# A change to a kernel

A Trainium2 kernel in raw Bass. Each change is traced through the code before it is run; then its result is given, and at the end why.

## The inputs

From the reference program:

~~~python
D_MODEL = 1024
BATCH = 1
SEQ = 128
DEPTH = 2
DEC_BATCH = 1
DEC_SEQ = 512
PAST_LEN = 128
GRID_W = 64
N_EVEN = (DEPTH + 1) // 2
N_ODD = DEPTH // 2
NORM_EPS = 1e-6
GDN_HEADS = 4
GDN_DK = 128
GDN_DV = 128
GDN_CONV_W = 5
GDN_CHUNK = 64
HY_CH = 512
HY_ORDER = 2
HY_CONV_W = 3
HY_EMB = 33
HY_BANDS = (HY_EMB - 1) // 2
HY_FILTER_HIDDEN = 64
HY_DECAY_TARGET = 1e-2
HY_SHORT_DECAY_PCT = 0.3
HY_LONG_DECAY_PCT = 1.5
GQA_HEADS = 4
GQA_KV_HEADS = 2
GQA_HEAD_DIM = 128
MLA_HEADS = 4
MLA_Q_RANK = 256
MLA_KV_RANK = 128
MLA_NOPE_DIM = 128
MLA_ROPE_DIM = 64
MLA_V_DIM = 128
ROPE_THETA = 10000.0
Q_BLOCK = 128
GDN_QK_W = GDN_HEADS * GDN_DK
GDN_W = GDN_HEADS * GDN_DV
EVEN_SPLITS = (GDN_QK_W, GDN_QK_W, GDN_W, 2 * GDN_HEADS, 2 * GDN_HEADS, GDN_W, HY_CH, HY_CH, HY_CH, HY_CH)
EVEN_IN = sum(EVEN_SPLITS)
EVEN_MIX = GDN_W + HY_CH
GQA_W = GQA_HEADS * GQA_HEAD_DIM
GQA_KV_W = GQA_KV_HEADS * GQA_HEAD_DIM
MLA_W = MLA_HEADS * MLA_V_DIM
ODD_IN = sum(ODD_SPLITS)
~~~

The reference program's inputs, by name, type and shape:

~~~text
x_prompt: float32 [1, 128, 1024]
x_sample: float32 [1, 512, 1024]
state_gdn_fwd: float32 [1, 1, 4, 128, 128]
state_gdn_bwd: float32 [1, 1, 4, 128, 128]
cache_gqa_k: float32 [1, 1, 128, 2, 128]
cache_gqa_v: float32 [1, 1, 128, 2, 128]
cache_mla_ckv: float32 [1, 1, 128, 128]
cache_mla_kpe: float32 [1, 1, 128, 64]
c: float32 [1, 1024]
c_ctx: float32 [1024]
mod_w: float32 [2, 1024, 3072]
mod_b: float32 [2, 3072]
pre_norm_g: float32 [2, 1024]
post_norm_g: float32 [2, 1024]
even_in_w: float32 [1, 1024, 4112]
gdn_conv_w: float32 [1, 5, 1536]
gdn_a_log: float32 [1, 2, 4]
gdn_dt_bias: float32 [1, 2, 4]
gdn_norm_g: float32 [1, 128]
hyena_conv_w: float32 [1, 3, 1536]
hyena_conv_b: float32 [1, 1536]
hyena_ffn_w1: float32 [1, 33, 64]
hyena_ffn_b1: float32 [1, 64]
hyena_ffn_w2: float32 [1, 64, 64]
hyena_ffn_b2: float32 [1, 64]
hyena_ffn_w3: float32 [1, 64, 2048]
hyena_sin_freq: float32 [1, 2, 64]
hyena_bias: float32 [1, 2, 512]
even_out_w: float32 [1, 1024, 1024]
odd_in_w: float32 [1, 1024, 2496]
gqa_q_norm_g: float32 [1, 128]
gqa_k_norm_g: float32 [1, 128]
mla_q_norm_g: float32 [1, 256]
mla_q_up: float32 [1, 256, 768]
mla_kv_norm_g: float32 [1, 128]
mla_kv_up: float32 [1, 128, 1024]
odd_out_w: float32 [1, 1024, 1024]
~~~

## The kernel

This version passes the check below. Parts that the changes do not touch are left out, as marked.

~~~python
import math
from contextlib import ExitStack
import numpy as np
import concourse.bass as bass
from concourse import mybir
F32 = mybir.dt.float32
I32 = mybir.dt.int32
ALU = mybir.AluOpType
ACT = mybir.ActivationFunctionType
AXX = mybir.AxisListType.X
P = 128
D = 1024
KD = D // P
LS, LP = 512, 128
NT = (LS + LP) // P
TS = LS // P
TP = TS
TOK = LS + LP
# ... lines 19 to 24 left out
RQ, RKV, ROPE = 256, 128, 64
WC = 256
# ... lines 27 to 31 left out
LEVELS = [16, 32, 64]
# ... lines 33 to 44 left out
FILLS = [("film", 2), ("vectors", 2), ("film2", 2), ("filt0", 2 * NT), row((0, 0)), ("filt1", 2 * NT),
         col((0, 0)), row((0, 1)), row((0, 2))] \
    + SPEC_PAIRS[0:2] + [col((0, 1)), col((0, 2)), row((0, 3))] + SPEC_PAIRS[2:4] + [col((0, 3)), row((0, 4))] \
    + SPEC_PAIRS[4:6] + [col((0, 4)), row((0, 5))] + SPEC_PAIRS[6:7] + [col((0, 5)), row((0, 6))] \
    + SPEC_PAIRS[7:9] + [col((0, 6)), row((0, 7))] + SPEC_PAIRS[9:10] + [col((0, 7))] \
    + [("hT0", 2 * NT)] + with_two("hv0", 0) + with_two("hv1", 2) + with_two("hx10", 4) + [("tr_hv", NT)] \
    + with_two("hx11", 6) + with_two("hx20", 8) \
    + [("tr_hx", NT), ("fft0", 10), ("hx21", 3), ("hg0", 3), ("fft0_back", 5), ("ab", 1), ("fft1", 10), ("hg1", 3),
       ("in_q0", 3), ("fft1_back", 5)] + with_two("in_q1", 10) + [
         ("in_k0", 3), ("cumsum", 1), ("tr_q", NT), ("in_k1", 3), ("in_v0", 3), ("tr_k", NT),
         ("sums01", 4), ("in_v1", 3), ("back", 2 * NT), ("keys01", 4), ("sums23", 4), ("in_z1", 3), ("sums4", 2),
         ("tr_v", NT),
         ("inv0", CHAINS[0]), ("inv0_0", 3 * CHAINS[0]), ("keys2", 2), ("inv0_1", 3 * CHAINS[0]), ("keys3", 2),
         ("inv0_2", 3 * CHAINS[0]), ("keys4", 2), ("in_z0", 3),
         ("inv1", CHAINS[1]), ("inv1_0", 3 * CHAINS[1]), ("inv1_1", 3 * CHAINS[1]), ("inv1_2", 3 * CHAINS[1]),
         ("scan", 10 * NT),
# ... lines 61 to 68 stand in the diff
    start, at = {}, 0
    for name, n in fills:
        start[name] = at
# ... lines 72 to 80 stand in the diff
        n = {"s": 5, "t": 5, "p": 1}[kind] if UNITS[u][0] == "sample" else 1
        table[u] = dict(table[u] or {}, **{kind: at})
        at += n
        if kind == "p" and u in GATE_UNITS:
            table[u]["g"] = at
            at += 2
    return table
def inverse_fills(start):
    sums = {0: start["sums01"], 1: start["sums01"] + 2, 2: start["sums23"], 3: start["sums23"] + 2,
            4: start["sums4"]}
    keys = {0: start["keys01"], 1: start["keys01"] + 2, 2: start["keys2"], 3: start["keys3"], 4: start["keys4"]}
    groups = []
    for n, tiles in enumerate(GROUPS):
        groups.append({"tiles": tiles, "chains": [(t, d) for t in tiles for d in range(2)], "T1": start[f"inv{n}"],
                       "levels": [start[f"inv{n}_{l}"] for l in range(len(LEVELS))]})
    return groups, sums, keys
SCAN = [TP, 0, 1, 2, 3]
NORM_ORDER = [TP, 1, 2, 0, 3]
def constants():
# ... lines 100 to 120 left out
    for name, n in (("", LS), ("_p", LP)):
        order = times if n == LS else np.arange(n)
# ... lines 123 to 130 left out
        out["k_pos" + name] = np.ascontiguousarray(
            np.concatenate([tt, np.cos(f * wpos), -np.sin(f * wpos)], axis=-1).astype(f32)[order].T)
        deltas = np.abs(np.linspace(math.log(1e-2) / 1.5, math.log(1e-2) / 0.3, CH, dtype=f32))
        out["k_window" + name] = np.exp(-tt * deltas[None, :]).astype(f32)[order]
    pos = np.arange(LS)
    parts = []
    for width in (128, ROPE):
# ... lines 138 to 148 left out
def program(nc, a, out, consts):
    start = fill_starts(FILLS)
    ctx = ExitStack()
    with ctx:
        def sb(name, shape, dt=F32):
            return ctx.enter_context(nc.sbuf_tensor(name, shape, dt))
        def sem(name):
            return ctx.enter_context(nc.semaphore(name))
# ... lines 157 to 176 left out
        ssum = sb("ssum", [P, 2, 2, 4])
        nmax = sb("nmax", [P, 2, 4])
        rsum = sb("rsum", [P, 2, 4])
# ... lines 180 to 184 left out
        phase = sb("phase", [P, 28704])
        def view(at, *shape):
            n = int(np.prod(shape))
            v = phase[:, at:at + n]
# ... lines 189 to 240 left out
        base = [[pflat[:, at:at + BASE * n].rearrange("p (h c) -> p h c", h=n) for at in (192, 192 + BASE * n)]
                for n in TH]
        bases = [pflat[:, 192:192 + 2 * BASE * n].rearrange("p (h c) -> p h c", h=2 * n) for n in TH]
        part = [[pflat[:, at:at + BASE * n].rearrange("p (h c) -> p h c", h=n) for at in (576, 768)] for n in TH]
# ... lines 245 to 249 left out
        rr, vn, S, Sp = dec[0], dec[1], gm0[0], gm0[1]
# ... lines 251 to 256 left out
        rope, g_rows = view(7936, TS, 384), view(9472, 3, P)
        q_up, kv_up = view(9856, 2, 768), view(11392, 1024)
        c_k, c_ckv, c_kpe = view(12416, 2 * P), view(12672, P), view(12800, ROPE)
        oq, ok = view(13056, H, TOK), view(15616, 2, TOK + P)
        mqT, ckvT = view(17152, 2, TOK), view(18432, TOK + P)
        qnT, qpT = view(19200, H, TOK), view(21760, H, TOK)
        qpe, knT = view(24320, NT, WC), view(25600, H, TOK + P)
        vm, kpT = hflat[:, 0:3072].rearrange("p (t n) -> p t n", t=NT + 1), hflat[:, 3072:3072 + TOK + P]
        prob = [view(0, H, 640), view(2560, H, 640)]
# ... lines 266 to 323 left out
        kd_ready = sem("kd_ready")
        S_ready = sem("S_ready")
        osq_ready = sem("osq_ready")
        oss_ready = sem("oss_ready")
        orstd_ready = sem("orstd_ready")
        on_ready = sem("on_ready")
        diag_ready = sem("diag_ready")
        ysq_ready = sem("ysq_ready")
        yrstd_ready = sem("yrstd_ready")
        x_ready = sem("x_ready")
        z_ready = sem("z_ready")
        osum_ready = sem("osum_ready")
        oinv_ready = sem("oinv_ready")
        onorm_ready = sem("onorm_ready")
        qpe_ready = sem("qpe_ready")
        cache_out = sem("cache_out")
        wide_zero = sem("wide_zero")
        max_ready = sem("max_ready")
        prob_ready = sem("prob_ready")
        hy_rows = [start[name] for name in ("hv0", "hv1", "hx10", "hx11", "hx20", "hx21")]
        hy_gates = [start["hg0"], start["hg1"]]
        tr_hy = [start["tr_hv"], start["tr_hx"]]
        qkv_f = [start[f"in_{c}{j}"] for c in "qkv" for j in range(2)]
        spec_f = [[start["spec%d" % (5 * o + j // 2)] + j % 2 for j in range(10)] for o in range(2)]
        row_f = {which: start[row(which)[0]] for which in EARLY + LATE + LAST}
        col_f = {which: start[col(which)[0]] for which in EARLY + LATE + LAST}
# ... lines 350 to 356 stand in the diff
        def wait_full(eng, f):
            eng.wait_ge(bank_full[f % BANKS], f // BANKS + 1)
        def wait_free(eng, f):
            if f >= BANKS:
                eng.wait_ge(bank_free[f % BANKS], f // BANKS)
        def wait_drained(eng, f):
            eng.wait_ge(bank_free[f % BANKS], f // BANKS + 1)
        def full(f):
            return bank_full[f % BANKS]
        def free(f):
            return bank_free[f % BANKS]
        def wchunk(i):
# ... lines 369 to 371 left out
        def toks(t):
            return slice(t * P, t * P + P)
        def cols(t):
            return slice(t * P, t * P + P) if t < TS else slice(CMP, CMP + P)
        def halves(ap, b):
            return ap.rearrange("p (h n two b) -> p h n two b", h=H, two=2, b=b)
        def chunk_list():
# ... lines 379 to 401 left out
            for n, c0 in enumerate((GQ0, GQ0 + WC, GK0, GK0 + WC, MQ0, MQ0 + WC)):
                lst.append((odd, c0, WC if n < 5 else RKV + ROPE, start["in_tm"] + NT * n + NT - 1))
            for j, c0 in enumerate((GG0, GG0 + WC, MG0, MG0 + WC)):
                lst.append((odd, c0, WC, start["in_g"] + 3 * j + 2))
            for j in range(4):
                lst.append((a["odd_out_w"][0], WC * j, WC, start["out1"] + NT * j + NT - 1))
# ... lines 408 to 425 left out
        def _(sp):
            for half in range(2):
                at = slice(64 * half, 64 * half + 64)
                sp.dma_start(film_w[at, 258:260], a["hyena_sin_freq"][0].rearrange("l c -> c l")).then_inc(film_col, 16)
                sp.dma_start(film_w[at, 256:257], a["hyena_ffn_b1"][0].rearrange("(c o) -> c o", o=1))\
# ... lines 431 to 447 left out
            sp.dma_start(window[:, 0:TS, :], consts["k_window"].rearrange("(t p) n -> p t n", p=P)).then_inc(window_in, 16)
            sp.dma_start(window[:, TP, :], consts["k_window_p"]).then_inc(window_in, 16)
# ... lines 450 to 456 left out
            sp.dma_start(x[:, 0:TS, :], a["x_sample"][0].rearrange("(t p) d -> p t d", p=P)).then_inc(x_in, 16)
            sp.dma_start(x[:, TP, :], a["x_prompt"][0]).then_inc(x_in, 16)
            for i in range(3, len(chunks)):
                load_chunk(i)
            for t in range(NT):
                sp.wait_ge(x_ready, NT + t + 1)
                dst = out["y_sample"][0, toks(t), :] if t < TS else out["y_prompt"][0]
# ... lines 464 to 466 left out
        def _(pool):
# ... lines 468 to 537 left out
            def root_heads(n):
                pool.wait_ge(oss_ready, n + 1)
                st = slice(4 * NORM_ORDER[n], 4 * NORM_ORDER[n] + 4)
                inverse_roots(stat[:, 1, st], stat[:, 0, st], P, orstd_ready)
            for i, s in enumerate(SCAN):
                for d in range(2):
                    t = s if d == 0 or s == TP else TS - 1 - s
# ... lines 545 to 567 left out
            pool.dma_start(x[:, 0:TS, :], a["x_sample"][0].rearrange("(t p) d -> p t d", p=P)).then_inc(xback_in, 16)
            pool.dma_start(x[:, TP, :], a["x_prompt"][0]).then_inc(xback_in, 16)
# ... lines 570 to 580 left out
            pool.dma_start(rope, consts["k_rope"].rearrange("(t p) n -> p t n", p=P)).then_inc(odd_in, 16)
# ... lines 582 to 584 left out
            pool.dma_start(kv_up, a["mla_kv_up"][0]).then_inc(odd_in, 16)
            pool.dma_start(c_k, a["cache_gqa_k"][0, 0].rearrange("t h d -> t (h d)")).then_inc(odd_in, 16)
            pool.dma_start(c_ckv, a["cache_mla_ckv"][0, 0]).then_inc(odd_in, 16)
            pool.dma_start(c_kpe, a["cache_mla_kpe"][0, 0]).then_inc(odd_in, 16)
            wait_full(pool, start["in_g"] + 11)
            nc.gpsimd.memset(kpT[ROPE:P, :], 0.0).then_inc(wide_zero, 1)
            pool.wait_ge(wide_zero, 1)
            nc.gpsimd.memset(qpT[ROPE:P, :, :], 0.0).then_inc(wide_zero, 1)
            pool.wait_ge(wide_zero, 2)
            pool.wait_ge(onorm_ready, NT)
            wait_drained(pool, start["in_tm"] + 6 * NT - 1)
            pool.dma_start(out["new_gqa_k"][0, 0].rearrange("t h d -> t (h d)"), ztm[:, TP, 2, :]).then_inc(stored, 16)
            pool.dma_start(out["new_gqa_v"][0, 0].rearrange("t h d -> t (h d)"), v_all[:, TP, :]).then_inc(stored, 16)
            pool.dma_start(out["new_mla_ckv"][0, 0], ztm[:, TP, 4, 0:RKV]).then_inc(stored, 16)
            pool.dma_start(out["new_mla_kpe"][0, 0], ztm[:, TP, 4, RKV:RKV + ROPE]).then_inc(stored, 16)
            pool.wait_ge(stored, 96)
            nc.gpsimd.memset(rsum[:, :, :], 0.0).then_inc(cache_out, 1)
            pool.wait_ge(acol_ready, 4)
            wait_full(pool, start["tr_att"] + 3 * NT - 1)
            for n in range(2 * KD):
                if n == KD:
                    wait_full(pool, units[GATE_UNITS[0]]["g"] + 1)
                nc.gpsimd.tensor_tensor(diag1[:, n % KD, :], ident[:, :],
                                        gcol_l[1][:, n % KD, n // KD:n // KD + 1].broadcast_to([P, P]),
                                        ALU.mult).then_inc(diag_ready, 1)
            for t in range(NT):
                pool.wait_ge(ysq_ready, NT + t + 1)
                inverse_roots(yst[:, 1, t:t + 1], yst[:, 0, t:t + 1], D, yrstd_ready)
        @block.scalar
        def _(act):
            steps = [0]
            def chained(ins):
# ... lines 617 to 619 left out
            def square_x(layer, t):
# ... lines 621 to 626 left out
                nc.scalar.activation(sqs_l[layer], x[:, t, :], ACT.Square, accum_out=stat[:, 0, t:t + 1])\
# ... lines 628 to 664 left out
            def scale_x(t):
                act.wait_ge(rstd_ready, t + 1)
                nc.scalar.activation(x[:, t, :], x[:, t, :], ACT.Copy, scale=stat[:, 1, t:t + 1])\
                    .then_inc(xn_ready, 1)
            act.wait_ge(taps_ready, 4)
            for o in range(2):
# ... lines 671 to 685 left out
                for s, dst in enumerate((specP, specQ)):
                    take_even(spec_f[o][8 + s], dst[o][:, TP, :])
# ... lines 688 to 692 left out
            def modulate_x(layer, tiles):
                for t in tiles:
# ... lines 695 to 698 left out
                    for k in range(4):
                        c = 0 if t < TS else 1
                        ins = nc.scalar.activation(hT[:, k, toks(t)], bank(f)[:, k * P:k * P + P],
                                                   ACT.Identity, bias=modc_l[layer][:, k, c:c + 1],
                                                   scale=acol_l[layer][:, k, c:c + 1])
# ... lines 704 to 746 left out
            chained(nc.scalar.activation(gsm[:, T1, :, :], gsm[:, T1, :, :], ACT.Exp))
            nc.scalar.activation(gsm[:, T1, :, :], gsm[:, T1, :, :], ACT.Ln, bias=1.0)
            nc.scalar.activation(alog, alog, ACT.Exp)
            nc.scalar.activation(gsm[:, BE, :, :], ab[:, :, 8:16], ACT.Exp, scale=-1.0).then_inc(g_act, 1)
# ... lines 751 to 754 left out
            def take_decays(t):
                for d in range(2):
# ... lines 757 to 760 left out
                    for h in range(H):
                        ins = nc.scalar.activation(dec[t % 2][:, d, h * P:h * P + P], bank(f)[:, h * P:h * P + P],
                                                   ACT.Relu, bias=gsm[:, CS, t, 4 * d + h:4 * d + h + 1], scale=-1.0)
                    ins.then_inc(free(f), 1)
                    wait_drained(act, f)
                    nc.scalar.activation(dec[t % 2][:, d, :], dec[t % 2][:, d, :], ACT.Exp, scale=-1.0)\
# ... lines 767 to 771 left out
            nc.scalar.activation(gsm[:, EG, :, :], gsm[:, CS, :, :], ACT.Exp)
            nc.scalar.activation(gsm[:, GL, :, :], gsm[:, TOT, :, :], ACT.Exp)
            nc.scalar.activation(gsm[:, KDF, :, :], gsm[:, KDF, :, :], ACT.Exp).then_inc(g_act, 1)
# ... lines 775 to 783 left out
            chained(nc.scalar.activation(stat[:, 1, :], stat[:, 0, :], ACT.Ln, scale=float(P), bias=eps[:, 1:2]))
            chained(nc.scalar.activation(gsm[:, T3, :, 0:4], gsm[:, T3, :, 0:4], ACT.Ln, bias=eps[:, 0:1]))
            nc.scalar.activation(stat[:, 1, :], stat[:, 1, :], ACT.Exp, scale=-0.5)
            nc.scalar.activation(gsm[:, T3, :, 0:4], gsm[:, T3, :, 0:4], ACT.Exp, scale=-0.5).then_inc(rinv_ready, 1)
            take_rows(qkv_f[5], 11)
            for t in range(NT):
                for n, dst in enumerate((qT, kT)):
                    f = start["back"] + 2 * t + n
                    wait_full(act, f)
                    nc.scalar.activation(dst[:, :, toks(t)], bank(f).rearrange("p (h c) -> p h c", h=H), ACT.Copy)\
# ... lines 794 to 817 left out
            def square_heads(n):
                t = NORM_ORDER[n]
                step = {TP: 0, 1: 3, 2: 3, 0: 4, 3: 4}[t]
# ... lines 821 to 835 left out
            def take_output(layer):
                for j in range(4):
                    for t in range(NT):
# ... lines 839 to 842 left out
                        if j == 3:
# ... lines 844 to 848 left out
                            nc.scalar.activation(sqs, y[:, t, :], ACT.Square, accum_out=yst[:, 0, t:t + 1])\
# ... lines 850 to 863 left out
            for j in range(6):
                for t in range(NT):
                    f = start["in_tm"] + NT * j + t
                    n = WC if j < 5 else RKV + ROPE
# ... lines 868 to 871 left out
            for t in range(NT):
                z = ztm[:, t, :, :].rearrange("p j c -> p (j c)")
                for n in range(8):
# ... lines 875 to 877 left out
                    nc.scalar.activation(pflat[:, lo:lo + w], z[:, lo:lo + w], ACT.Square,
                                         accum_out=ostat[:, 0, t, n:n + 1]).then_inc(z_ready, 1)
            act.wait_ge(osum_ready, 1)
            chained(nc.scalar.activation(ostat[:, 1, :, :], ostat[:, 0, :, :], ACT.Ln))
            nc.scalar.activation(ostat[:, 1, :, :], ostat[:, 1, :, :], ACT.Exp, scale=-0.5).then_inc(oinv_ready, 1)
            for j in range(4):
                take_gates(start["in_g"] + 3 * j, 2 * j)
            for t in range(NT + 1):
                f = start["tr_att"] + 3 * t
                if t < NT:
                    f += 1
                    wait_full(act, f)
                    nc.scalar.activation(ok[:, :, toks(t)], bank(f)[:, 0:2 * P].rearrange("p (h c) -> p h c", h=2),
                                         ACT.Copy)
                    for k in range(2):
                        ins = nc.scalar.activation(mqT[:, k, toks(t)], bank(f)[:, (2 + k) * P:(3 + k) * P], ACT.Copy,
                                                   scale=vec1[:, 97 + k:98 + k])
                    ins.then_inc(free(f), 1)
                    f += 1
                    wait_full(act, f)
                    nc.scalar.activation(ckvT[:, toks(t)], bank(f)[:, 0:P], ACT.Copy)
                    nc.scalar.activation(kpT[0:ROPE, toks(t)], bank(f)[0:ROPE, P:2 * P], ACT.Copy).then_inc(free(f), 1)
                else:
                    wait_full(act, f)
                    nc.scalar.activation(ok[:, :, toks(t)], bank(f)[:, 0:2 * P].rearrange("p (h c) -> p h c", h=2),
                                         ACT.Copy)
# ... lines 904 to 911 stand in the diff
                f = start["q_nope"] + H
                wait_full(act, f)
                nc.scalar.activation(dst[:, :, LS:TOK], bank(f).rearrange("p (h c) -> p h c", h=H), ACT.Copy)\
                    .then_inc(free(f), 1)
            for t in range(NT):
                f = start["q_pe"] + t
# ... lines 918 to 923 stand in the diff
            for g in range(2):
                f = start["k_nope"] + H + g
                wait_full(act, f)
                nc.scalar.activation(knT[:, 2 * g:2 * g + 2, LS:TOK + P],
                                     bank(f).rearrange("p (h c) -> p h c", h=2), ACT.Copy).then_inc(free(f), 1)
            for t in range(NT + 1):
                f = start["v_up"] + t
                wait_full(act, f)
                nc.scalar.activation(vm[:, t, :], bank(f), ACT.Copy).then_inc(free(f), 1)
            for t in range(NT):
                f = start["tr_qpe"] + t
# ... lines 935 to 967 stand in the diff
                    exponentials(u + 2)
                if u in GATE_UNITS:
                    take_gate_rows(units[u]["g"], 2 * GATE_UNITS.index(u), 1)
            take_output(1)
        @block.tensor
        def _(pe):
            def mm(o, l, r, first=True, last=True):
                return nc.tensor.matmul(o, l, r, start=first, stop=last)
            idn = ident[:, :]
            def keep_busy(f, n):
                wait_free(pe, f)
                for _ in range(n):
                    mm(bank(f), idn, masks[:, :])
# ... lines 981 to 1027 left out
            for o in range(2):
                for t in range(NT):
                    for s in range(2):
                        f = start[f"filt{o}"] + 2 * t + s
                        wait_free(pe, f)
                        mm(bank(f), h2[:, toks(t)], w3[:, o, s, :]).then_inc(full(f), 1)
# ... lines 1034 to 1038 left out
            def spectrum(o, j):
# ... lines 1040 to 1043 left out
                parts = [[(cos[0], p[:, 0, :])], [(cos[2], p[:, 2, :])],
# ... lines 1045 to 1049 left out
                         [(dft_p[:, 0:P], p[:, TP, :])], [(dft_p[:, P:2 * P], m[:, TP, :])]][j]
                for n, (table, taps) in enumerate(parts):
                    ins = mm(bank(f), table, taps, n == 0, n == len(parts) - 1)
# ... lines 1053 to 1065 left out
            def turn_x(layer, src):
                for t in range(NT):
                    if layer == 1:
                        for which in {0: LAST[0:2], 1: LAST[2:3], 2: LAST[3:4]}.get(t, ()):
                            gather_modulation(which)
                        keep_busy(turned_f[1][2 * t], (2, 1, 1, 2, 2)[t])
# ... lines 1072 to 1111 left out
            def parity_cols(t):
                return slice(t, LS, 4) if t < TS else cols(t)
# ... lines 1114 to 1124 left out
            for o in range(2):
# ... lines 1126 to 1134 left out
                for s in range(2):
                    wait_free(pe, f)
                    mm(bank(f), dft_p[:, s * P:s * P + P], hy_v[:, TP, :]).then_inc(full(f), 1)
# ... lines 1138 to 1147 left out
                Yp = [YP[:, TP, :], YQ[:, TP, :]]
                pe.wait_ge(YQ_ready, 2 * o + 2)
                if o == 0:
                    for r in (0, 2, 1, 3):
                        pe.wait_ge(Ysum_ready, 1 + r % 2)
                        wait_free(pe, f)
                        for k, part in enumerate((Yc, Ys)):
                            ins = mm(bank(f), idft[:, k, toks(r)], part[r], k == 0, k == 1)
# ... lines 1156 to 1165 left out
                    for t in range(NT):
                        for k in range(KD):
                            ins = mm(bank(f)[:, 16 * t:16 * t + 16], hT[:, k, toks(t)], abw[:, k, :], k == 0, k == KD - 1)
                    ins.then_inc(full(f), 1)
                else:
                    pe.wait_ge(Ysum_ready, 4)
                    for m in range(4):
                        wait_free(pe, f)
                        for r in (0, 2, 1, 3):
                            for k, part in enumerate((Yc, Ys)):
                                ins = mm(bank(f)[:, r:LS:4], part[r][:, m * P:m * P + P], idft[:, k, toks(r)],
# ... lines 1177 to 1197 left out
            def key_products(t):
                for m, other in enumerate((kT, qT)):
                    f = key_f[t] + m
                    wait_free(pe, f)
                    for h in range(H):
                        ins = mm(bank(f)[:, h * P:h * P + P], kT[:, h, toks(t)], other[:, h, toks(t)])
# ... lines 1204 to 1222 left out
            keep_busy(sum_f[0], 5)
# ... lines 1224 to 1226 left out
            keep_busy(start["back"], 4)
# ... lines 1228 to 1238 left out
            keep_busy(start["tr_v"], 2)
            turn_cm(start["tr_v"], v_cm, 12)
            wait_drained(pe, start["back"] + 2 * NT - 1)
            for g in inv_groups:
                chains, nch = g["chains"], len(g["chains"])
                keep_busy(g["T1"], 5 if g is inv_groups[1] else 3)
# ... lines 1245 to 1274 left out
            for i, s in enumerate(SCAN):
                fs = start["scan"] + 10 * i
                St = Sp if s == TP else S
                tt = [s, s if s == TP else TS - 1 - s]
                for d in range(2):
# ... lines 1280 to 1286 left out
                    for h in range(H):
                        ins = mm(bank(fs + d)[:, h * P:h * P + P], kT[:, h, toks(tt[d])], St[:, d, h * P:h * P + P])
                    ins.then_inc(full(fs + d), 1)
                for d in range(2):
                    wait_free(pe, fs + 2 + d)
                    for h in range(H):
                        ins = mm(bank(fs + 2 + d)[:, h * P:h * P + P], qT[:, h, toks(tt[d])],
# ... lines 1294 to 1317 left out
            for n, t in enumerate(NORM_ORDER):
                keep_busy(start["tr_o"] + n, 1)
                pe.wait_ge(on_ready, n + 1)
                turn4(start["tr_o"] + n, lambda h: o_acc[:, t, h * P:h * P + P])
            def project_out(base):
                for j in range(4):
                    i = chunk_of[base + NT * j + NT - 1]
                    wait_chunk(pe, i)
                    for t in range(NT):
                        f = base + NT * j + t
                        wait_free(pe, f)
                        for k in range(KD):
                            ins = mm(bank(f)[:, 0:WC], mix[:, k, toks(t)], wchunk(i)[:, k, :], k == 0, k == KD - 1)
# ... lines 1331 to 1337 left out
            for j in range(6):
                n = WC if j < 5 else RKV + ROPE
                i = chunk_of[start["in_tm"] + NT * j + NT - 1]
                wait_chunk(pe, i)
                for t in range(NT):
# ... lines 1343 to 1347 left out
                    for k in range(KD):
                        ins = mm(bank(f)[:, 0:n], hT[:, k, toks(t)], wchunk(i)[:, k, 0:n], k == 0, k == KD - 1)
# ... lines 1350 to 1353 left out
            for t in range(NT + 1):
                f = start["tr_att"] + 3 * t
                if t < NT:
                    pe.wait_ge(onorm_ready, t + 1)
                    turn4(f, lambda h: ztm[:, t, h // 2, (h % 2) * P:(h % 2) * P + P])
                    turn4(f + 1, lambda h: ztm[:, t, 2 + h // 2, (h % 2) * P:(h % 2) * P + P])
                    wait_free(pe, f + 2)
                    nc.tensor.transpose(bank(f + 2)[:, 0:P], ztm[:, t, 4, 0:P], idn)
                    nc.tensor.transpose(bank(f + 2)[0:ROPE, P:2 * P], ztm[:, t, 4, P:P + ROPE], idn)\
                        .then_inc(full(f + 2), 1)
                else:
                    pe.wait_ge(odd_in, 160)
                    wait_free(pe, f)
                    for h in range(2):
                        nc.tensor.transpose(bank(f)[:, h * P:h * P + P], c_k[:, h * P:h * P + P], idn)
                    nc.tensor.transpose(bank(f)[:, 2 * P:3 * P], c_ckv, idn)
                    nc.tensor.transpose(bank(f)[0:ROPE, 3 * P:4 * P], c_kpe, idn).then_inc(full(f), 1)
# ... lines 1371 to 1376 stand in the diff
                for k in range(2):
                    ins = mm(bank(f), qw[:, k, h, 0:P], mqT[:, k, 0:LS], k == 0, k == 1)
                ins.then_inc(full(f), 1)
            f = start["q_nope"] + H
            wait_free(pe, f)
            for h in range(H):
                for k in range(2):
                    ins = mm(bank(f)[:, h * P:h * P + P], qw[:, k, h, 0:P], mqT[:, k, LS:TOK], k == 0, k == 1)
            ins.then_inc(full(f), 1)
            for t in range(NT):
                f = start["q_pe"] + t
                wait_free(pe, f)
# ... lines 1389 to 1394 stand in the diff
                mm(bank(f), kw[:, h, 0:P], ckvT[:, 0:LS]).then_inc(full(f), 1)
            for g in range(2):
                f = start["k_nope"] + H + g
                wait_free(pe, f)
                for h in range(2):
                    ins = mm(bank(f)[:, h * WC:h * WC + WC], kw[:, 2 * g + h, 0:P], ckvT[:, LS:TOK + P])
                ins.then_inc(full(f), 1)
            for t in range(NT + 1):
                f = start["v_up"] + t
                wait_free(pe, f)
                mm(bank(f), ckvT[:, toks(t)], kw[:, :, P:2 * P]).then_inc(full(f), 1)
            for t in range(NT):
                f = start["tr_qpe"] + t
                if t < TS:
                    pe.wait_ge(qpe_ready, t + 1)
                else:
                    wait_drained(pe, start["q_pe"] + t)
                wait_free(pe, f)
# ... lines 1413 to 1444 stand in the diff
                    turn4(f + k, lambda g: prob[u % 2][:, g, k * P:k * P + P])
            def values(u):
                kind, h0 = UNITS[u]
                n = 5 if kind == "sample" else 1
                f = units[u]["p"]
                wait_free(pe, f)
                wait_drained(pe, units[u]["t"] + n - 1)
                def vals(h, t):
                    return v_all[:, t, (h // 2) * P:(h // 2) * P + P] if h < 4 else vm[:, t, (h - 4) * P:(h - 3) * P]
                if kind == "sample":
                    for k in range(5):
                        ins = mm(bank(f), vals(h0, k if k < TS else NT), probT[u % 2][:, k, :], k == 0, k == 4)
                else:
                    for g in range(4):
                        ins = mm(bank(f)[:, g * P:g * P + P], vals(h0 + g, TP), probT[u % 2][:, 0, g * P:g * P + P])
# ... lines 1460 to 1467 stand in the diff
                    scores(u + 2)
                values(u)
                if u in GATE_UNITS:
                    n = GATE_UNITS.index(u)
                    spread_gates(units[u]["g"], (2 * n, 2 * n + 1), diag1, 16 + 8 * (n + 1))
            wait_drained(pe, units[-1]["p"])
            project_out(start["out1"])
        @block.vector
        def _(dve):
            steps = [0]
            def chained(ins):
                steps[0] += 1
# ... lines 1480 to 1523 left out
            for o in range(2):
                for t in range(NT):
# ... lines 1526 to 1531 left out
                    if t in (0, TP):
# ... lines 1533 to 1578 left out
            def modulate_x(layer):
                for t in range(NT):
                    f = turned_f[layer][2 * t + 1]
                    wait_full(dve, f)
                    for k in range(4, KD):
                        c = 0 if t < TS else 1
                        ins = ts(hT[:, k, toks(t)], bank(f)[:, (k - 4) * P:(k - 4) * P + P],
# ... lines 1586 to 1618 left out
            for o in range(2):
# ... lines 1620 to 1630 left out
                lower, upper = slice(0, 2), slice(2, 4)
# ... lines 1632 to 1662 left out
                tt(YP[:, TP, :], bank(f), specP[o][:, TP, :], ALU.mult)
                tt(YQ[:, TP, :], bank(f), specQ[o][:, TP, :], ALU.mult).then_inc(free(f), 1)
                wait_full(dve, f + 1)
                tt(s0, bank(f + 1), specQ[o][:, TP, :], ALU.mult)
                tt(s1, bank(f + 1), specP[o][:, TP, :], ALU.mult).then_inc(free(f + 1), 1)
                wait_drained(dve, f + 1)
                tt(YP[:, TP, :], YP[:, TP, :], s0, ALU.subtract)
                tt(YQ[:, TP, :], YQ[:, TP, :], s1, ALU.add).then_inc(Y_ready, 1)
# ... lines 1671 to 1674 left out
                if o == 0:
                    for t in (0, 2, 1, 3, TP):
# ... lines 1677 to 1760 left out
            def invert_blocks(n):
# ... lines 1762 to 1774 left out
                for s_ in range(BASE - 1):
                    made = []
                    for d in range(2):
                        e = s_ if d == 0 else BASE - 1 - s_
                        later = slice(e + 1, BASE) if d == 0 else slice(0, e)
# ... lines 1780 to 1783 left out
                    for d in range(2):
                        e = s_ if d == 0 else BASE - 1 - s_
                        later = slice(e + 1, BASE) if d == 0 else slice(0, e)
# ... lines 1787 to 1797 left out
            def merge_level(g, l):
                chains, nch = g["chains"], len(g["chains"])
                fl, b = g["levels"][l], LEVELS[l]
                for m, (t, d) in enumerate(chains):
                    wait_full(dve, fl + m)
                    at = 160 + 64 * (len(LEVELS) * d + l)
                    stt(Xl[t][:, d, :].rearrange("p (h c) -> p h c", h=H),
                        bank(fl + m)[:, 0:256].rearrange("p (h c) -> p h c", h=H), -1.0,
                        levels[:, at:at + 64].unsqueeze(1).broadcast_to([P, H, 64]), ALU.mult, ALU.mult)\
# ... lines 1807 to 1827 left out
            def sum_squares(n):
                dve.wait_ge(osq_ready, n + 1)
                st = slice(4 * NORM_ORDER[n], 4 * NORM_ORDER[n] + 4)
# ... lines 1831 to 1837 left out
            for i, s in enumerate(SCAN):
# ... lines 1839 to 1841 left out
                St = Sp if s == TP else S
                tl = [s, s if s == TP else TS - 1 - s]
# ... lines 1844 to 1889 left out
            for n, t in enumerate(NORM_ORDER):
                f = start["tr_o"] + n
                wait_full(dve, f)
                mv = mix[:, 0:4, toks(t)]
                stt(mv, heads(bank(f)), vec1[:, 96:97], mv, ALU.mult, ALU.mult).then_inc(free(f), 1)
            def post_norm(layer, t):
                dve.wait_ge(yrstd_ready, NT * layer + t + 1)
                chained(stt(y[:, t, :], y[:, t, :], yst[:, 1, t:t + 1], gb_l[layer][:, 0 if t < TS else 1, :],
# ... lines 1898 to 1916 left out
            def rotate(v, n, width, cos, sin):
                b = width // 4
                scratch = pflat[:, 0:n * width]
                def split(ap, heads_):
                    return ap.rearrange("p (h a two b) -> p h a two b", h=heads_, a=2, two=2, b=b)
                def table(ap, i):
                    return ap.rearrange("p (a two b) -> p a two b", a=2, two=2, b=b)[:, :, i, :]\
                        .unsqueeze(1).broadcast_to([P, n, 2, b])
                for i in range(2):
                    ins = tt(split(scratch, n)[:, :, :, i, :], split(v, n)[:, :, :, 1 - i, :], table(sin, i), ALU.mult)
                chained(ins)
                vh = v.rearrange("p (h c) -> p h c", h=n)
                chained(tt(vh, vh, cos.unsqueeze(1).broadcast_to([P, n, width]), ALU.mult))
                return tt(v, v, scratch, ALU.add)
            for t in range(NT):
# ... lines 1932 to 1935 left out
                    if g is not None:
                        chained(ins)
                        chained(tt(v, v, g_rows[:, g, :].unsqueeze(1).broadcast_to([P, n, w]), ALU.mult))
                if t < TS:
                    chained(ins)
                    chained(rotate(z[:, 0:4 * P], 4, P, rope[:, t, 0:P], rope[:, t, P:2 * P]))
                    chained(rotate(z[:, 4 * P:6 * P], 2, P, rope[:, t, 0:P], rope[:, t, P:2 * P]))
                    ins = rotate(z[:, 9 * P:9 * P + ROPE], 1, ROPE, rope[:, t, 2 * P:2 * P + ROPE],
                                 rope[:, t, 2 * P + ROPE:2 * P + 2 * ROPE])
                ins.then_inc(onorm_ready, 1)
                dve.wait_ge(onorm_ready, t + 1)
            for t in range(NT):
# ... lines 1948 to 1958 stand in the diff
                f = units[u]["s"]
                if kind == "sample":
                    wait_full(dve, f)
                    chained(nc.vector.tensor_reduce(smax[:, u % 2, 1, :], heads(bank(f)), AXX, ALU.max))
                    for g in range(4):
                        wait_full(dve, f + 1 + g)
                        chained(nc.vector.tensor_reduce(smax[:, u % 2, 0, g:g + 1], bank(f + 1 + g), AXX, ALU.max))
                        ts(nmax[:, u % 2, g:g + 1], smax[:, u % 2, 0, g:g + 1], smax[:, u % 2, 1, g:g + 1], -scale,
                           ALU.max, ALU.mult).then_inc(max_ready, 1)
                else:
                    wait_full(dve, f)
                    chained(nc.vector.tensor_reduce(smax[:, u % 2, 0, :], heads(bank(f)), AXX, ALU.max))
                    ts(nmax[:, u % 2, :], smax[:, u % 2, 0, :], -scale, None, ALU.mult).then_inc(max_ready, 4)
            def normalise(u):
                kind, h = UNITS[u]
                f = units[u]["s"]
                if kind == "sample":
                    wait_drained(dve, f)
                    chained(tt(ssum[:, u % 2, 1, :], ssum[:, u % 2, 0, :], ssum[:, u % 2, 1, :], ALU.add))
                else:
                    wait_drained(dve, f)
                chained(nc.vector.reciprocal(rsum[:, u % 2, :], ssum[:, u % 2, 1, :]))
                width = 640 if kind == "sample" else P
                for g in range(4):
                    ts(prob[u % 2][:, g, 0:width], prob[u % 2][:, g, 0:width], rsum[:, u % 2, g:g + 1], None,
                       ALU.mult).then_inc(prob_ready, 1)
            def gate_output(u):
                kind, h = UNITS[u]
                f = units[u]["p"]
                wait_full(dve, f)
                if kind == "sample":
# ... lines 1990 to 1999 stand in the diff
                    normalise(u + 2)
                gate_output(u)
            for t in range(NT):
                post_norm(1, t)
_INS = ['x_prompt', 'x_sample', 'state_gdn_fwd', 'state_gdn_bwd', 'cache_gqa_k', 'cache_gqa_v', 'cache_mla_ckv',
        'cache_mla_kpe', 'c', 'c_ctx', 'mod_w', 'mod_b', 'pre_norm_g', 'post_norm_g', 'even_in_w', 'gdn_conv_w',
        'gdn_a_log', 'gdn_dt_bias', 'gdn_norm_g', 'hyena_conv_w', 'hyena_conv_b', 'hyena_ffn_w1', 'hyena_ffn_b1',
        'hyena_ffn_w2', 'hyena_ffn_b2', 'hyena_ffn_w3', 'hyena_sin_freq', 'hyena_bias', 'even_out_w', 'odd_in_w',
        'gqa_q_norm_g', 'gqa_k_norm_g', 'mla_q_norm_g', 'mla_q_up', 'mla_kv_norm_g', 'mla_kv_up', 'odd_out_w']
_OUTS = [('y_prompt', (1, LP, D)), ('y_sample', (1, LS, D)), ('new_gdn_fwd', (1, 1, H, P, P)),
         ('new_gdn_bwd', (1, 1, H, P, P)), ('new_gqa_k', (1, 1, LP, 2, P)), ('new_gqa_v', (1, 1, LP, 2, P)),
         ('new_mla_ckv', (1, 1, LP, RKV)), ('new_mla_kpe', (1, 1, LP, ROPE))]
def kernel(**inputs):
# ... lines 2013 to 2015 left out
    arrays, ins, outs, tables = {}, {}, {}, {}
    for name in _INS:
        v = np.ascontiguousarray(inputs[name])
        arrays[f"in_{name}"] = v
        ins[name] = nc.dram_tensor(f"in_{name}", v.shape, mybir.dt.from_np(v.dtype), kind="ExternalInput").ap()
    for name, v in constants().items():
        arrays[name] = v
        tables[name] = nc.dram_tensor(name, v.shape, F32, kind="ExternalInput").ap()
    for name, shape in _OUTS:
        outs[name] = nc.dram_tensor(f"out_{name}", shape, F32, kind="ExternalOutput").ap()
# ... lines 2026 to 2028 left out
~~~

## The check

Each version is built for the chip and then run in the instruction-level simulator with its race detector on. The run must end, and the outputs must be finite and agree with the reference within bounds. A version can fail by a data race, a semaphore race, a deadlock, NaN or inf, wrong values, a read of memory that it has not written, or a refusal by the build. The simulator fills memory that was never written with NaN and refuses most reads of bytes that still belong to an earlier tile. The race detector takes semaphore waits and drains, with what follows from them, as order. Queue order serves between TensorE's matmuls and transposes, except in the row-tile case below; on another engine it does not order a compute instruction's write after an earlier compute instruction's read, whatever the distance. It also counts as data races, when nothing orders them, two engines on one PSUM bank and 32-partition quadrant, reads included; two matmuls from different row tiles of one tiling mode into one bank and quadrant; and two Pool instructions in which different Q7 cores both read or both write the same 16 partitions, the cores being counted from each operand's start partition. A wait on an engine's compute instruction covers its earlier compute instructions. Most reads of SBUF or PSUM bytes last written under another tensor's name are refused, padding included.

## Change 1, to the kernel above

~~~diff
--- before.py
+++ after.py
@@ -61,8 +61,8 @@
          ("gate0", 4), ("tr_o", NT), ("out0", 4 * NT),
          row(LAST[0]), row(LAST[1]), ("hT1.0", 2), row(LAST[2]), ("hT1.1", 2), row(LAST[3]), ("hT1.2", 6),
          col(LAST[0]), col(LAST[1]), col(LAST[2]), col(LAST[3]), ("in_tm", 6 * NT), ("in_g", 12), ("tr_att", 3 * NT + 1),
-         ("q_nope", 5), ("q_pe", NT), ("k_nope", 6), ("v_up", NT + 1), ("tr_qpe", NT),
-         ("att", 8 * 11 + 2 * 3 + 4), ("out1", 4 * NT)]
+         ("score0", 5), ("q_nope", 5), ("q_pe", NT), ("score1", 5), ("k_nope", 6), ("v_up", NT + 1), ("tr_qpe", NT),
+         ("att", 8 * 11 + 2 * 3 + 4 - 10), ("out1", 4 * NT)]
 UNITS = [("sample", 0), ("sample", 1), ("sample", 2), ("sample", 3), ("prompt", 0),
          ("sample", 4), ("sample", 5), ("sample", 6), ("sample", 7), ("prompt", 4)]
 def fill_starts(fills):
@@ -72,9 +72,10 @@
         at += n
     return start
 GATE_UNITS = (4, 6)
-def unit_fills(at):
-    table = [None] * len(UNITS)
-    order = [("s", 0), ("s", 1)]
+def unit_fills(start):
+    at = start["att"]
+    table = [{"s": start["score%d" % u]} if u < 2 else None for u in range(len(UNITS))]
+    order = []
     for u in range(len(UNITS)):
         order += [("t", u)] + ([("s", u + 2)] if u + 2 < len(UNITS) else []) + [("p", u)]
     for kind, u in order:
@@ -350,7 +351,7 @@
         turned_f = [start["hT0"] + n for n in range(2 * NT)], \
             [start["hT1.%d" % min(n // 2, 2)] + (n % 2 if n < 4 else n - 4) for n in range(2 * NT)]
         inv_groups, sum_f, key_f = inverse_fills(start)
-        units = unit_fills(start["att"])
+        units = unit_fills(start)
         last_tr = [g["levels"][-1] + 3 * len(g["chains"]) - 1 for g in inv_groups]
         def bank(f):
             return ps[:, f % BANKS, :]
@@ -904,8 +905,27 @@
                     nc.scalar.activation(ckvT[:, toks(t)], bank(f)[:, 2 * P:3 * P], ACT.Copy)
                     nc.scalar.activation(kpT[0:ROPE, toks(t)], bank(f)[0:ROPE, 3 * P:4 * P], ACT.Copy)\
                         .then_inc(free(f), 1)
+            def exponentials(u):
+                kind, h = UNITS[u]
+                scale = (P if h < 4 else P + ROPE) ** -0.5
+                f = units[u]["s"]
+                if u >= 2:
+                    wait_full(act, units[u - 2]["t"] + (4 if UNITS[u - 2][0] == "sample" else 0))
+                for g in range(4):
+                    act.wait_ge(max_ready, 4 * u + g + 1)
+                    keys = slice(LS, 640) if kind == "sample" else slice(0, P)
+                    if kind == "sample":
+                        nc.scalar.activation(prob[u % 2][:, g, 0:LS], bank(f + 1 + g), ACT.Exp, scale=scale,
+                                             bias=nmax[:, u % 2, g:g + 1], accum_out=ssum[:, u % 2, 0, g:g + 1])\
+                            .then_inc(free(f + 1 + g), 1)
+                    ins = nc.scalar.activation(prob[u % 2][:, g, keys], bank(f)[:, g * P:g * P + P], ACT.Exp,
+                                               scale=scale, bias=nmax[:, u % 2, g:g + 1],
+                                               accum_out=ssum[:, u % 2, 1, g:g + 1])
+                ins.then_inc(free(f), 1)
             for n, dst in ((0, qnT),):
                 for h in range(H):
+                    if h == 3:
+                        exponentials(0)
                     f = start["q_nope"] + h
                     wait_full(act, f)
                     nc.scalar.activation(dst[:, h, 0:LS], bank(f), ACT.Copy).then_inc(free(f), 1)
@@ -918,6 +938,8 @@
                 wait_full(act, f)
                 nc.scalar.activation(qpe[:, t, :], bank(f)[:, 0:WC], ACT.Copy).then_inc(free(f), 1)
             for h in range(H):
+                if h == 3:
+                    exponentials(1)
                 f = start["k_nope"] + h
                 wait_full(act, f)
                 nc.scalar.activation(knT[:, h, 0:LS], bank(f), ACT.Copy).then_inc(free(f), 1)
@@ -935,33 +957,12 @@
                 wait_full(act, f)
                 nc.scalar.activation(qpT[0:ROPE, :, toks(t)], bank(f)[0:ROPE, :].rearrange("p (h c) -> p h c", h=H),
                                      ACT.Copy).then_inc(free(f), 1)
-            def exponentials(u):
-                kind, h = UNITS[u]
-                scale = (P if h < 4 else P + ROPE) ** -0.5
-                f = units[u]["s"]
-                if u >= 2:
-                    wait_full(act, units[u - 2]["t"] + (4 if UNITS[u - 2][0] == "sample" else 0))
-                else:
-                    act.wait_ge(cache_out, 1)
-                for g in range(4):
-                    act.wait_ge(max_ready, 4 * u + g + 1)
-                    keys = slice(LS, 640) if kind == "sample" else slice(0, P)
-                    if kind == "sample":
-                        nc.scalar.activation(prob[u % 2][:, g, 0:LS], bank(f + 1 + g), ACT.Exp, scale=scale,
-                                             bias=nmax[:, u % 2, g:g + 1], accum_out=ssum[:, u % 2, 0, g:g + 1])\
-                            .then_inc(free(f + 1 + g), 1)
-                    ins = nc.scalar.activation(prob[u % 2][:, g, keys], bank(f)[:, g * P:g * P + P], ACT.Exp,
-                                               scale=scale, bias=nmax[:, u % 2, g:g + 1],
-                                               accum_out=ssum[:, u % 2, 1, g:g + 1])
-                ins.then_inc(free(f), 1)
             def take_probT(u):
                 kind, h = UNITS[u]
                 for k in range(5 if kind == "sample" else 1):
                     f = units[u]["t"] + k
                     wait_full(act, f)
                     nc.scalar.activation(probT[u % 2][:, k, :], bank(f), ACT.Copy).then_inc(free(f), 1)
-            exponentials(0)
-            exponentials(1)
             for u in range(len(UNITS)):
                 take_probT(u)
                 if u + 2 < len(UNITS):
@@ -1371,6 +1372,28 @@
             wait_drained(pe, start["tr_att"] + 3 * NT)
             qw = q_up.rearrange("p k (h c) -> p k h c", h=H)
             kw = kv_up.rearrange("p (h c) -> p h c", h=H)
+            def scores(u):
+                kind, h0 = UNITS[u]
+                f = units[u]["s"]
+                def product(o, h, q, keys):
+                    if h < 4:
+                        return mm(o, oq[:, h, q], ok[:, h // 2, keys])
+                    mm(o, qnT[:, h - 4, q], knT[:, h - 4, keys], True, False)
+                    return mm(o, qpT[:, h - 4, q], kpT[:, keys], False, True)
+                if kind == "sample":
+                    wait_free(pe, f)
+                    for g in range(4):
+                        ins = product(bank(f)[:, g * P:g * P + P], h0, toks(g), toks(NT))
+                    ins.then_inc(full(f), 1)
+                    for g in range(4):
+                        wait_free(pe, f + 1 + g)
+                        product(bank(f + 1 + g), h0, toks(g), slice(0, LS)).then_inc(full(f + 1 + g), 1)
+                else:
+                    wait_free(pe, f)
+                    for g in range(4):
+                        ins = product(bank(f)[:, g * P:g * P + P], h0 + g, toks(TP), toks(TP))
+                    ins.then_inc(full(f), 1)
+            scores(0)
             for h in range(H):
                 f = start["q_nope"] + h
                 wait_free(pe, f)
@@ -1389,6 +1412,7 @@
                 for k in range(2):
                     ins = mm(bank(f)[:, 0:WC], mqT[:, k, toks(t)], qw[:, k, :, P:P + ROPE], k == 0, k == 1)
                 ins.then_inc(full(f), 1)
+            scores(1)
             for h in range(H):
                 f = start["k_nope"] + h
                 wait_free(pe, f)
@@ -1413,32 +1437,9 @@
                 for h in range(H):
                     ins = nc.tensor.transpose(bank(f)[0:ROPE, h * P:h * P + P], qpe[:, t, h * ROPE:(h + 1) * ROPE], idn)
                 ins.then_inc(full(f), 1)
-            def scores(u):
-                kind, h0 = UNITS[u]
-                f = units[u]["s"]
-                def product(o, h, q, keys):
-                    if h < 4:
-                        return mm(o, oq[:, h, q], ok[:, h // 2, keys])
-                    mm(o, qnT[:, h - 4, q], knT[:, h - 4, keys], True, False)
-                    return mm(o, qpT[:, h - 4, q], kpT[:, keys], False, True)
-                if kind == "sample":
-                    wait_free(pe, f)
-                    for g in range(4):
-                        ins = product(bank(f)[:, g * P:g * P + P], h0, toks(g), toks(NT))
-                    ins.then_inc(full(f), 1)
-                    for g in range(4):
-                        wait_free(pe, f + 1 + g)
-                        product(bank(f + 1 + g), h0, toks(g), slice(0, LS)).then_inc(full(f + 1 + g), 1)
-                else:
-                    wait_free(pe, f)
-                    for g in range(4):
-                        ins = product(bank(f)[:, g * P:g * P + P], h0 + g, toks(TP), toks(TP))
-                    ins.then_inc(full(f), 1)
             def turn_probabilities(u):
                 kind, h0 = UNITS[u]
                 f = units[u]["t"]
-                if u == 0:
-                    keep_busy(f, 5)
                 pe.wait_ge(prob_ready, 4 * u + 4)
                 n = 5 if kind == "sample" else 1
                 for k in range(n):
@@ -1460,8 +1461,6 @@
                 ins.then_inc(full(f), 1)
             wait_drained(pe, start["tr_qpe"] + NT - 1)
             pe.wait_ge(wide_zero, 2)
-            scores(0)
-            scores(1)
             for u in range(len(UNITS)):
                 turn_probabilities(u)
                 if u + 2 < len(UNITS):
@@ -1948,11 +1947,6 @@
                 f = start["tr_att"] + 3 * t
                 wait_full(dve, f)
                 nc.vector.tensor_copy(oq[:, :, toks(t)], heads(bank(f))).then_inc(free(f), 1)
-            for t in range(TS):
-                wait_drained(dve, start["q_pe"] + t)
-                rotate(qpe[:, t, :], 4, ROPE, rope[:, t, 2 * P:2 * P + ROPE],
-                       rope[:, t, 2 * P + ROPE:2 * P + 2 * ROPE]).then_inc(qpe_ready, 1)
-                dve.wait_ge(qpe_ready, t + 1)
             def maxima(u):
                 kind, h = UNITS[u]
                 scale = (P if h < 4 else P + ROPE) ** -0.5
@@ -1990,10 +1984,15 @@
                     tt(mix[:, h, 0:LS], bank(f), mix[:, h, 0:LS], ALU.mult).then_inc(free(f), 1)
                 else:
                     tt(mix[:, h:h + 4, LS:TOK], heads(bank(f)), mix[:, h:h + 4, LS:TOK], ALU.mult).then_inc(free(f), 1)
-            dve.wait_ge(cache_out, 1)
             for u in range(2):
                 maxima(u)
                 normalise(u)
+                if u == 0:
+                    for t in range(TS):
+                        wait_drained(dve, start["q_pe"] + t)
+                        rotate(qpe[:, t, :], 4, ROPE, rope[:, t, 2 * P:2 * P + ROPE],
+                               rope[:, t, 2 * P + ROPE:2 * P + 2 * ROPE]).then_inc(qpe_ready, 1)
+                        dve.wait_ge(qpe_ready, t + 1)
             for u in range(len(UNITS)):
                 if u + 2 < len(UNITS):
                     maxima(u + 2)
~~~

### Trace

1. Hunks in order.
 - FILLS: `("score0", 5)` goes before `q_nope`, `("score1", 5)` after `q_pe`, and `att` shrinks by 10.
 - `unit_fills(start)`: units 0 and 1 take "s" from score0 and score1. The call site follows.
 - ScalarE: `exponentials` is defined earlier, without `act.wait_ge(cache_out, 1)`. `exponentials(0)` runs before q_nope 3 and `exponentials(1)` before k_nope 3.
 - TensorE: `scores(0)` runs before q_nope and `scores(1)` before k_nope. The `keep_busy(f, 5)` for u == 0 is gone.
 - VectorE: the q_pe rotations move between `normalise(0)` and `maxima(1)`. `dve.wait_ge(cache_out, 1)` is gone.
 - Buffers touched: prob, nmax, ssum, smax, rsum, oq, ok, qpe and PSUM banks. Semaphores: bank_full, bank_free, max_ready, prob_ready, qpe_ready, cache_out.

2. Fill numbers. Let A = start["tr_att"]. With NT = 5, tr_att holds A..A+15, score0 A+16..A+20, q_nope A+21..A+25, q_pe A+26..A+30, score1 A+31..A+35, k_nope A+36..A+41, v_up A+42..A+47, tr_qpe A+48..A+52, and att starts at A+53. The old att total is 88+6+4 = 98. Two sample "s" groups leave, so 88 remain, matching `- 10`. For u = 0 the order gives t0 (5), s2 (5), p0 (1). The last unit adds t9 and p9. `dict(table[u] or {}, ...)` keeps the preset "s". Numbering is consistent.

3. Does the bank rotation deadlock? BANKS is left out of the print; PSUM has 8 banks of 2 KiB and `bank(f)` holds 512 fp32, so 8 is taken. q_nope 3 is A+24, which needs A+16 (score0's first bank) freed. That is freed at the end of `exponentials(0)`, which ScalarE runs after q_nope 2 and before q_nope 3. q_nope 0..2 (A+21..A+23) need A+13..A+15, which ScalarE frees earlier. `exponentials(0)` needs max_ready 1..4 from `maxima(0)`, which needs only A+16..A+20 full. No cycle.

4. Second trip. k_nope 3 is A+39 and needs A+31, freed by `exponentials(1)` just before ScalarE turns to k_nope 3. `maxima(1)` follows the rotations, which wait for q_pe A+26..A+29 drained. ScalarE drains those before k_nope. TensorE reaches `scores(1)` without waiting for VectorE's rotations. tr_qpe waits qpe_ready 1..4, given before `maxima(1)`. In the main loop `turn_probabilities(0)` waits prob_ready 4 and the next trip waits 8; both come from the two early `normalise` calls. No hang appears.

5. Semaphore thresholds. max_ready gets 4 per unit, in unit order on VectorE, and ScalarE waits `4 * u + g + 1`. The bank_free increments of bank A+16 and A+24 come in order from ScalarE, and TensorE fills A+24 only after A+16 is free. No wait is open to two competing increments here.

6. What did cache_out protect? The Pool code is unchanged:
 `pool.wait_ge(stored, 96)`
 `nc.gpsimd.memset(rsum[:, :, :], 0.0).then_inc(cache_out, 1)`.
 The memset writes all of rsum, both halves. VectorE's `normalise(0)` runs `nc.vector.reciprocal(rsum[:, u % 2, :], ssum[:, u % 2, 1, :])` and then four `ts(...)` that read `rsum[:, u % 2, g:g + 1]`. Formerly VectorE passed `dve.wait_ge(cache_out, 1)` first. Is any other chain left from the memset to the reciprocal?

7. Tracing the chain backwards. `normalise(0)` waits `wait_drained(dve, f)` with f = A+16, from ScalarE's `exponentials(0)`. That waits max_ready (VectorE) and no longer waits cache_out. `maxima(0)` waits for full on A+16..A+20, from TensorE's `scores(0)`. TensorE has waited onorm_ready, odd_in 160 and bank frees. odd_in increments come from DMAs that Pool issues before the memset. `pe.wait_ge(wide_zero, 2)` stands later, before the main loop, and wide_zero is itself incremented before the stores. Neither covers the memset. diag_ready, given after it, is waited on in the gate work of unit 4. Nothing puts the memset before the reciprocal.

8. The opposite direction: is the memset held until VectorE is done with rsum? Pool waits onorm_ready NT, the drain of in_tm's last fill, and stored 96 from four output DMAs plus earlier ones. None follows `normalise(0)`. So on [P, 2, 4] of rsum, a Pool write and VectorE's write and reads are unordered on every schedule. A memset landing between reciprocal and `ts` would even zero the probabilities. This is a data race.

9. Do the probability buffers race with the stores? prob spans phase columns 0..5119. ztm's view is left out. If it sits at 0 with 5*256 per tile, tile TP starts at 5120, clear of prob. The placement is not printed, so no verdict rests on it. `ztm[:, t]` reads by TensorE's transposes are ordered through the full counts.

10. Is oq complete when `scores(0)` reads it? VectorE copies tile t from A+3t and frees that bank. TensorE's first group on A+16 reads `oq[:, 0, toks(g)]` for g = 0..3. Tile 3 comes from A+9. Up to there TensorE has waited frees for A+8 (to fill A+16) and lower fills, and A+15 through `wait_drained(pe, start["tr_att"] + 3 * NT)`, a ScalarE increment. A+9's free is first waited by `wait_free(pe, f + 1)` for A+17, after the first group is issued. ScalarE's work on A+10..A+15 does not wait for VectorE's copy of tile 3. So the g = 3 matmul also reads oq tile 3 unordered with the VectorE copy. Tiles 0, 1 and 2 (A+0, A+3, A+6) are covered by the waits for A+8, A+11 and A+14, provided turn4 (its body is left out) waits for a free bank like its neighbours. A second race, of the same kind.

11. Remaining places. `ok[:, :, toks(NT)]` comes from A+15, drained first. The rotations share `pflat` scratch on VectorE only, with qpe_ready waits between trips. Operands are the same instructions as before on the same engines, and are legal. `keep_busy` removal drops a filler only; its `wait_free` is still expected in turn4.

12. Weighing. No deadlock, numbering error or uninitialised read shows. Two unordered pairs show: Pool's rsum memset against VectorE's `normalise`, unordered on every schedule, and VectorE's oq tile 3 copy against TensorE's first score group. The forecast is that the race detector reports a data race, before any value comparison matters.

Verdict before the run: it fails with a data race (chance of passing: 4 in 100).

### Result

The version failed with a data race.

~~~text
RaceCondition: Single-core race (core 0)
READ(phase) without proper synchronization with prior op WRITE(phase) which is DVE instruction #935, but this READ is only synchronized with DVE instructions through #934.
Prior Instruction I-7392 : DVE TensorCopy wait:S[bank_full7]>=60 out=[dt.float32@phase_set+13440:[[28704, 128], [640, 4], [1, 128]]] in=[dt.float32@ps_set+3584:[[4096, 128], [1, 512]]]  update:S[bank_free7]++1
Current Instruction I-4966 :  PE Matmult out=[dt.float32@ps_set+3456:[[4096, 128], [1, 128]]] in=[dt.float32@phase_set+16256:[[28704, 128], [1, 128]], dt.float32@phase_set+13440:[[28704, 128], [1, 128]]] start_tensor_calc=True stop_tensor_calc=True tile_size=(128, 128) tile_position=(0, 0)  update:S[bank_full6]++1
~~~

## Trying a fix

Step 10 found it: VectorE #935, waiting `bank_full7` >= 60, copies tile 3 to phase+13440 (13056+384), read by TensorE's g = 3 matmul into bank 6 at 3456. `scores(0)` needs a drain wait. Steps 6-8's rsum race needs `cache_out` back on VectorE.

~~~diff
--- before.py
+++ after.py
@@ -1394,4 +1394,5 @@
                         ins = product(bank(f)[:, g * P:g * P + P], h0 + g, toks(TP), toks(TP))
                     ins.then_inc(full(f), 1)
+            wait_drained(pe, start["tr_att"] + 3 * (NT - 1))
             scores(0)
             for h in range(H):
@@ -1985,4 +1986,5 @@
                 else:
                     tt(mix[:, h:h + 4, LS:TOK], heads(bank(f)), mix[:, h:h + 4, LS:TOK], ALU.mult).then_inc(free(f), 1)
+            dve.wait_ge(cache_out, 1)
             for u in range(2):
                 maxima(u)
~~~

VectorE's tile 4 copy comes after tiles 0 to 3, so its drain covers every oq tile. The `cache_out` wait orders the memset before `normalise(0)`, and before ScalarE's prob writes through `max_ready`. Neither adds a cycle: the copies need only tr_att, and Pool's printed waits before the memset need no score. The remaining risk is an overlap set by a left-out view, now reached earlier; passing is likely. Chance of passing: 87 in 100.

The patched version passed the check.

The pass confirms that the two hunks together clear the check, but neither was tested alone, and the patched version was not run on a chip. Both cure unordered pairs by real waits, with more order than these two pairs need: `3 * (TS - 1)` suffices before `scores(0)`, and for `rsum` a `cache_out` wait between `maxima(0)` and `normalise(0)`. The place chosen gives up the overlap of `maxima(0)` and `exponentials(0)` with the cache stores.

## Why change 1 failed

The deciding rule, that engines synchronise only through semaphores and unsynchronised access to one memory is a hazard, is in the Trainium skill's "Trainium Architecture — The Big Picture". Before the change the q_nope fills came ahead of every score and carried the bank wait that covers the copy; `dve.wait_ge(cache_out, 1)` ordered the memset of `rsum`. A chip could read a stale `oq` tile too; not run.

The trace in hindsight. Step 10 decided it: it names the reported pair and the first covering wait. Steps 6 to 8 name another pair, Pool's memset of `rsum` against `normalise(0)`. The printed lines support it, but the message does not report it and no run shows it alone; the patched version orders it by `cache_out`. Step 3 took BANKS as 8 from a left-out line; the message's bank numbers agree. Step 9 left the placement of `ztm` open, and the pass does not settle it: the patched version's `cache_out` wait, through `max_ready`, again puts the stores before the writes of `prob`. Step 10's condition on `turn4` was not needed: the printed `wait_free(pe, f + 2)` stands before A+8, A+11 and A+14, and the last of these covers the tile 2 copy, which agrees with "only synchronized with DVE instructions through #934". Step 11 expects a bank wait in `turn4`, whose body is left out; the message does not show it.

To carry over. When a matmul group is moved ahead of other PSUM fills, recount which waits precede its first group, and check that they cover every write by another engine to the SBUF operands that it reads. Where a wait is dropped, look also for the reads and writes that it ordered.
